# A change to a kernel

A Trainium2 kernel in raw Bass. Each change is traced through the code before it is run; then its result is given, and at the end why.

## The inputs

From the reference program:

~~~python
D_MODEL = 1024
BATCH = 1
SEQ = 512
DEPTH = 2
DEC_BATCH = 8
DEC_SEQ = 8
PAST_LEN = 256
PAGE_SIZE = 128
HEAD_DIM = 64
CONV_K = 4
RMS_EPS = 1e-6
MLP_HIDDEN = 4 * D_MODEL
QUERY_BLOCK = 128
N_AB = (DEPTH + 1) // 2
N_CD = DEPTH // 2
SSM_HEADS = D_MODEL // 64
SSM_HEAD_DIM = 64
SSM_INNER = SSM_HEADS * SSM_HEAD_DIM
SSM_GROUPS = 2
SSM_STATE = 128
SSM_CONV_DIM = SSM_INNER + 2 * SSM_GROUPS * SSM_STATE
SSM_CHUNK = 128
NSA_HEADS = D_MODEL // 64
NSA_KV_HEADS = 2
NSA_REP = NSA_HEADS // NSA_KV_HEADS
NSA_BLOCK = 64
NSA_TOPK = 16
NSA_WINDOW = 512
NSA_CMP_HIDDEN = 256
GDN_HEADS = D_MODEL // 128
GDN_HEAD_DIM = 128
GDN_WIDTH = GDN_HEADS * GDN_HEAD_DIM
GDN_CHUNK = 64
DIL_PATTERNS = ((128, 1), (512, 4), (2048, 16))
DIL_GROUPS = len(DIL_PATTERNS)
DIL_HEADS_PER_GROUP = 8
AB_IN = SSM_INNER + SSM_CONV_DIM + SSM_HEADS + NSA_HEADS * HEAD_DIM + 6 * NSA_KV_HEADS * HEAD_DIM + 3 * NSA_HEADS
AB_MIX = SSM_INNER + NSA_HEADS * HEAD_DIM
NEG = -1e30
~~~

The reference program's inputs, by name, type and shape:

~~~text
x_prompt: float32 [1, 512, 1024]
x_sample: float32 [8, 8, 1024]
cache_ssm_conv: float32 [1, 8, 3, 1536]
state_ssm: float32 [1, 8, 16, 64, 128]
cache_nsa_kv: float32 [1, 20, 128, 4, 2, 64]
cache_nsa_win_kv: float32 [1, 8, 256, 2, 2, 64]
cache_gdn_conv: float32 [1, 8, 3, 3072]
state_gdn: float32 [1, 8, 8, 128, 128]
cache_dil0_kv: float32 [1, 8, 128, 2, 8, 64]
cache_dil1_kv: float32 [1, 8, 256, 2, 8, 64]
cache_dil2_kv: float32 [1, 8, 256, 2, 8, 64]
page_table: int32 [8, 2]
norm_mix_pre: float32 [2, 1024]
norm_mix_post: float32 [2, 1024]
norm_mlp_pre: float32 [2, 1024]
norm_mlp_post: float32 [2, 1024]
mlp_w1: float32 [2, 1024, 4096]
mlp_w2: float32 [2, 4096, 1024]
ab_w_in: float32 [1, 1024, 4416]
ab_w_out: float32 [1, 2048, 1024]
ssm_conv_w: float32 [1, 4, 1536]
ssm_conv_b: float32 [1, 1536]
ssm_dt_bias: float32 [1, 16]
ssm_a_log: float32 [1, 16]
ssm_d: float32 [1, 16]
ssm_norm_w: float32 [1, 1024]
nsa_pe_k: float32 [1, 64, 64]
nsa_pe_v: float32 [1, 64, 64]
nsa_ck_w1: float32 [1, 4096, 256]
nsa_ck_w2: float32 [1, 256, 64]
nsa_cv_w1: float32 [1, 4096, 256]
nsa_cv_w2: float32 [1, 256, 64]
cd_w_in: float32 [1, 1024, 8720]
cd_w_out: float32 [1, 1536, 1024]
gdn_conv_w: float32 [1, 4, 3072]
gdn_dt_bias: float32 [1, 8]
gdn_a_log: float32 [1, 8]
gdn_norm_w: float32 [1, 128]
~~~

## The kernel

This version passes the check below. Parts that the changes do not touch are left out, as marked.

~~~python
from contextlib import ExitStack, contextmanager
import numpy as np
import concourse.bass as bass
from concourse import mybir
F32 = mybir.dt.float32
F32R = mybir.dt.float32r
I32 = mybir.dt.int32
ALU = mybir.AluOpType
ACT = mybir.ActivationFunctionType
AX = mybir.AxisListType
P = 128
D = 1024
KT = D // P
# ... lines 14 to 18 left out
TOK = SEQ + TS
HALF = TOK // 2
# ... lines 21 to 29 left out
SH = 16
SCONV = 1536
NH = 16
REP = 8
# ... lines 34 to 41 left out
SBLK = PAST // HD
# ... lines 43 to 57 left out
class Chain:
    def __init__(self, eng, sem):
        self.eng, self.sem, self.n = eng, sem, 0
# ... lines 61 to 94 left out
    K.at = {}
# ... lines 96 to 162 left out
    K.chunks = plan
    K.end, K.split_at, K.split_chunks = [], [], []
# ... lines 165 to 171 left out
    K.hi_sent = K.lo_sent = 0
    wide = set()
    for layer in range(2):
        wide |= set(range(K.at["mix", layer] + 6, K.at["mlp", layer] + 4 * MLP_ROUNDS))
    wide |= set(range(K.at["gz"], K.at["gz"] + 3))
    K.high_slot, K.high_free, held = [], [], {}
# ... lines 178 to 231 left out
    act.activation(ss, ss, ACT.Ln, scale=1.0 / n, bias=K.eps[0:ss.shape[0], :]).then_inc(link, 1)
    act.wait_ge(link, 1)
    return act.activation(ss, ss, ACT.Exp, scale=-0.5)
def half_of(b):
    return slice(b * HALF, (b + 1) * HALF)
# ... lines 237 to 360 left out
def wide_matmuls(K, pe, W, t, bank, half, ks=range(KT // 2)):
# ... lines 362 to 381 left out
def project(nc, K, name, units, masks=None, sync=None, early=(), ahead=0, wide_ahead=0):
# ... lines 383 to 455 left out
def initialise(nc, K):
    with ExitStack() as ctx:
        def tmp(name, shape, dt=I32):
            return ctx.enter_context(nc.sbuf_tensor(name, shape, dt))
# ... lines 460 to 468 left out
        with stage(nc, "iota_done", "dve_link", "x_zero") as (block, iota_done, dve_link, x_zero):
# ... lines 470 to 483 left out
            def _(pool):
                pool.memset(K.eps[:], EPS).then_inc(x_zero, 1)
                pool.memset(K.ones[:], 1.0).then_inc(x_zero, 1)
# ... lines 487 to 526 left out
class SampleMasks:
    def __init__(self, nc, ctx, rows, groups):
        self.rows, self.groups = rows, groups
        self.own, self.own2, self.own3 = (ctx.enter_context(nc.sbuf_tensor(f"i{rows}_own{i}", [P, 15, NS], I32)) for i in range(3))
        self.step = ctx.enter_context(nc.sbuf_tensor(f"i{rows}_row", [P, 1], I32))
        self.drawn, self.link = (ctx.enter_context(nc.semaphore(f"{n}{rows}")) for n in ("own_drawn", "own_link"))
# ... lines 533 to 560 left out
class LevelMasks:
    def __init__(self, nc, ctx):
        self.diff, self.xr, self.fi, self.pi, self.t1, self.t2, self.lo = (
            ctx.enter_context(nc.sbuf_tensor(f"l_{n}", [P, P], I32)) for n in ("diff", "xr", "fi", "pi", "t1", "t2", "lo"))
        self.drawn, self.link = (ctx.enter_context(nc.semaphore(n)) for n in ("level_drawn", "level_link"))
# ... lines 566 to 580 left out
class DilatedMasks:
    def __init__(self, nc, ctx):
        def tmp(name, shape):
            return ctx.enter_context(nc.sbuf_tensor(f"j_{name}", shape, I32))
        self.diff, self.t1, self.t2 = (tmp(n, [P, P]) for n in ("diff", "t1", "t2"))
        self.step, self.half = tmp("step", [P, 1]), tmp("half", [P, 1])
        self.key, self.kd, self.kd2 = (tmp(n, [P, PAST]) for n in ("key", "kd", "kd2"))
        self.hm = tmp("hm", [P, 2])
        self.sample = SampleMasks(nc, ctx, 1, ((0, 1), (1, 4), (2, 16)))
        self.drawn, self.link = (ctx.enter_context(nc.semaphore(n)) for n in ("dil_drawn", "dil_link"))
# ... lines 591 to 647 left out
def project_conv(nc, K, name, first, n_ch, HW, bias, SX, keep, work, state, qk=None, decays=None, ahead=0, levels=None):
# ... lines 649 to 654 left out
    before = K.end[first - 1] if first else 0
# ... lines 656 to 663 left out
    with stage(nc, f"{name}_raw", f"{name}_kept", f"{name}_tap", f"{name}_conv",
# ... lines 665 to 689 left out
        def _(pe):
# ... lines 691 to 695 left out
            for u in range(ahead // 2, n_ch + n_more):
# ... lines 697 to 702 left out
                if 0 <= u - 4 < n_sums:
# ... lines 704 to 708 left out
                    pe.matmul(K.PS[:, 7, 0:TS], K.ones[:], qk.RS[:, i, SEQ:TOK], start=True, stop=True).then_inc(summed, 1)
# ... lines 710 to 730 left out
        def roots(act, i0):
            logs_and_exps(act)
            for i in (i0, i0 + 2):
                x = qk.RS[:, i:i + 2, :]
                act.activation(x, x, ACT.Ln, scale=1.0, bias=K.eps[:]).then_inc(logged, 1)
            for i in (i0, i0 + 2):
                x = qk.RS[:, i:i + 2, :]
                act.wait_ge(logged, i // 2 + 1)
                act.activation(x, x, ACT.Exp, scale=-0.5).then_inc(rooted, 1)
        @block.scalar
        def _(act):
            if c:
                act.copy(in_halves(c.DTT[:, 0:TOK]), K.PS[0:SH, 6:8, 0:HALF]).then_inc(dt_out, 1)
            for u in range(n_ch):
# ... lines 745 to 752 left out
                act.copy(XC[:, u % 2, CONVK - 1:CONVK - 1 + HALF], K.PS[:, b, 0:HALF]).then_inc(raw_ready, 1)
                act.copy(XC[:, u % 2, CONVK - 1 + HALF:PW], K.PS[:, b + 1, 0:SEQ - HALF]).then_inc(raw_ready, 1)
                act.copy(s[:, :, CONVK - 1:], K.PS[:, b + 1, SEQ - HALF:HALF].rearrange("p (b s) -> p b s", b=NB)).then_inc(raw_ready, 1)
# ... lines 756 to 762 left out
                if 0 <= u - 1 < n_sums:
                    act.wait_ge(silu_done, u)
                    act.activation(qk.RS[:, u - 1, :], SX[:, u - 1, 0:TOK], ACT.Square).then_inc(squared, 1)
# ... lines 766 to 768 left out
                if c and u == 1:
                    act.wait_ge(exp_in, 1)
                    act.activation(c.sm[0][:], c.sm[0][:], ACT.Exp, scale=-1.0).then_inc(exp_out, 1)
# ... lines 772 to 855 left out
def units_ahead(K, pe, W, halves, pair=None):
# ... lines 857 to 877 left out
def ssm(nc, K, HW, rowp):
    NCH = SCONV // P
    with ExitStack() as ctx:
        def sb(name, shape):
            return ctx.enter_context(nc.sbuf_tensor(name, shape, F32))
# ... lines 883 to 903 left out
def ssd_tiles(nc, K, SX, Y, dt, la, dlast, acs, eacs, rowp, h0a):
    with ExitStack() as ctx:
        def sb(name, shape):
            return ctx.enter_context(nc.sbuf_tensor(name, shape, F32))
# ... lines 908 to 921 left out
        with ExitStack() as c2:
            UL = low[:, 0:1024].rearrange("p (s h n) -> p s h n", s=2, h=4)
            M = low[:, 1024:5120].rearrange("p (s h n) -> p s h n", s=2, h=SH)
            CB = c2.enter_context(nc.sbuf_tensor("d_CB", [P, 2, P], F32))
            ehl = c2.enter_context(nc.sbuf_tensor("d_ehl", [P, 2, SH], F32))
            with stage(nc, "tr_done", "x_copied", "ul_ready", "yd_ready", "tok_ready", "cb_done", "cb_masked", "r_done", "r_read",
# ... lines 928 to 1039 left out
                def _(act):
                    def rows(t):
# ... lines 1042 to 1045 left out
                        act.copy(xtok, K.PSF[:, 0:D]).then_inc(x_copied, 1)
                    def exps(t, hq):
# ... lines 1048 to 1050 left out
                        act.activation(m, m, ACT.Exp, scale=-1.0).then_inc(m_exp, 1)
                    def decay_masks(t):
                        for hq in range(4):
# ... lines 1054 to 1061 left out
                            act.activation(ehl[:, t % 2, 4 * hq:4 * hq + 4], R[:, :, P - 1], ACT.Exp).then_inc(r_read, 1)
# ... lines 1063 to 1071 left out
                def _(dve):
# ... lines 1073 to 1095 left out
                    def outputs(t):
# ... lines 1097 to 1100 left out
                        dve.tensor_tensor(Y[:, t, :], K.PSF[:, 2560:2560 + D], YD[:], ALU.add).then_inc(diag_read, 1)
# ... lines 1102 to 1106 left out
                    def state(t):
                        if t == 0:
                            dve.wait_ge(s_done, t + 1)
                            dve.tensor_copy(H[:], K.PSF[:, 1536:1536 + D]).then_inc(h_ready, 1)
                        else:
                            do(dve.tensor_tensor(heads(H[:]), heads(H[:]), bc(ehl[:, t % 2, :], 2, HD), ALU.mult))
                            dve.wait_ge(s_done, t + 1)
                            dve.tensor_tensor(H[:], H[:], K.PSF[:, 1536:1536 + D], ALU.add).then_inc(h_ready, 1)
# ... lines 1115 to 1135 left out
def ssd_sample(nc, K, Y, la, eacs, xdw, Btok, H, tmp, h0T, CTm, low, h0, request_state, chunk):
    HP = SH // 2
    GROUPS = 4
    with ExitStack() as ctx:
# ... lines 1140 to 1144 left out
        with stage(nc, "lax_ready", "bm_ready", "turned", "t_copied", "yoff_done", "cd_mm", "cd_ready", "s_mm", "s_read",
# ... lines 1146 to 1151 left out
            def _(act):
                for b in range(NB):
# ... lines 1154 to 1157 left out
                    if b == 0:
                        act.wait_ge(cd_mm, 1)
                        act.activation(cdv[:].rearrange("p q b -> p (q b)"), K.PS[:, 6, 0:HP * NB],
                                       ACT.Exp).then_inc(cd_ready, 1)
# ... lines 1162 to 1313 left out
def ssm_norm(nc, K, Y, chunk):
    with ExitStack() as ctx:
        SQ = ctx.enter_context(nc.sbuf_tensor("n_sq", [P, D], F32))
        ss = ctx.enter_context(nc.sbuf_tensor("n_ss", [P, TT], F32))
        nw = ctx.enter_context(nc.sbuf_tensor("n_w", [P, KT], F32))
        with stage(nc, "sq_done", "rs_link", "rs_done", "h_ready", "t_done", "yt_copied", "nw_in") as (
# ... lines 1320 to 1327 left out
            def _(act):
# ... lines 1329 to 1331 left out
                for t in range(TT):
                    if t:
                        act.wait_ge(sq_done, t)
                    act.activation(SQ[:], Y[:, t, :], ACT.Square, accum_out=ss[:, t:t + 1]).then_inc(sq_done, 1)
                inv_rms(act, K, ss[:], D, sq_done, TT, rs_link).then_inc(rs_done, 1)
                split_high(K, act, chunk + 1)
            @block.vector
            def _(dve):
                dve.wait_ge(rs_done, 1)
                dve.wait_ge(nw_in, 16)
                for t in range(TT + 1):
                    if t < TT:
                        dve.tensor_scalar(Y[:, t, :], Y[:, t, :], ss[:, t:t + 1], None, ALU.mult).then_inc(h_ready, 1)
# ... lines 1345 to 1368 left out
def nsa(nc, K):
    with ExitStack() as ctx:
        def sb(name, shape):
            return ctx.enter_context(nc.sbuf_tensor(name, shape, F32))
# ... lines 1373 to 1432 left out
        with ExitStack() as c2:
            pe_rows = c2.enter_context(nc.sbuf_tensor("a_pe", [32, 2, P], F32))
            w2 = c2.enter_context(nc.sbuf_tensor("a_w2", [P, 2, 2, HD], F32))
            rows = [c2.enter_context(nc.sbuf_tensor("a_rows", [P, 4096], F32)),
# ... lines 1437 to 1441 left out
def nsa_compress(nc, K, chunk, rows, pe_rows, w2, QT, KV, KTT, KCT, VC, VCZ, PCT, GT):
# ... lines 1443 to 1452 left out
    S = work[:, 1024:1536].rearrange("p (t h n) -> p t h n", t=NT, h=NH)
# ... lines 1454 to 1456 left out
    with stage(nc, "pe_turned", "k_turned", "k_copied", "turned", "t_copied", "hid_silu", "hid_turned", "hid_copied", "out_mm",
# ... lines 1458 to 1464 left out
        def _(act):
            def hidden(kv):
                act.wait_ge(K.mm, K.end[chunk + 4 * kv + 3])
# ... lines 1468 to 1472 left out
            act.activation(flat, flat, ACT.Exp, scale=SCALE).then_inc(exp_done, 1)
# ... lines 1474 to 1545 left out
        def _(dve):
# ... lines 1547 to 1572 left out
            for t in range(NT):
                ps = K.PS[:, 2, t * P:(t + 1) * P].rearrange("p (m g n) -> p g m n", m=REP, g=2)
# ... lines 1575 to 1603 left out
def nsa_prompt(nc, K, QT, KV, KTT, VCZ, PCT, GT, VC, GS):
    units = [(m, i, j) for m in range(REP) for i in range(NT) for j in range(2)]
    N = len(units)
    with ExitStack() as ctx:
        def sb(name, shape):
            return ctx.enter_context(nc.sbuf_tensor(name, shape, F32))
# ... lines 1610 to 1614 left out
        with stage(nc, "s_mm", "nm_ready", "exp_done", "r_ready", "p_even", "p_odd", "turned", "t_act", "t_dve", "pv_done",
# ... lines 1616 to 1697 left out
            def _(act):
# ... lines 1699 to 1704 left out
                for u in range(N):
# ... lines 1706 to 1711 left out
                    for g in range(2):
                        act.wait_ge(nm_ready, 2 * u + g + 1)
                        act.activation(E[:, u % 3, g, 0:L], E[:, u % 3, g, 0:L], ACT.Exp, scale=-1.0,
                                       bias=mx[:, u % 3, g:g + 1], accum_out=sm[:, u % 3, g:g + 1]).then_inc(exp_done, 1)
# ... lines 1716 to 1772 left out
def nsa_sample(nc, K, KV, KTT, KCT, GS):
# ... lines 1774 to 1777 left out
    with ExitStack() as ctx:
        def sb(name, shape):
            return ctx.enter_context(nc.sbuf_tensor(name, shape, F32))
# ... lines 1781 to 1790 left out
        with stage(nc, "k_turned", "k_copied", "c_mm", "c_ready", "c_exp", "s_mm", "nm_ready", "exp_done", "p_ready",
# ... lines 1792 to 1798 left out
            def _(pe):
# ... lines 1800 to 1812 left out
                def scores(b):
# ... lines 1814 to 1817 left out
                    for j, (new, old) in enumerate(((0, NS), (PAST, 0))):
                        bank = 2 + 2 * (b % 2) + j
                        pe.matmul(K.PS[:, bank, new:new + NS], request_queries(KV, b), KTT[:, j, t0:t0 + NS], start=True, stop=True)
                        pe.matmul(K.PS[:, bank, old:old + PAST], request_queries(KV, b), KTb[:, b % 2, j * PAST:(j + 1) * PAST],
# ... lines 1822 to 1856 left out
            def _(act):
# ... lines 1858 to 1863 left out
                for b in range(NB):
# ... lines 1865 to 1868 left out
                    for j in range(2):
                        act.wait_ge(nm_ready, 2 * b + j + 1)
                        act.activation(E[:, b % 4, cols[j]], E[:, b % 4, cols[j]], ACT.Exp, scale=-1.0, bias=mx[:, b, j:j + 1],
                                       accum_out=sm[:, b, j:j + 1]).then_inc(exp_done, 1)
                    if b == 0:
                        act.wait_ge(c_ready, 1)
                        act.activation(Pc[:], Pc[:], ACT.Exp, scale=SCALE).then_inc(c_exp, 1)
            @block.vector
            def _(dve):
# ... lines 1878 to 1886 left out
                def compressed_front():
                    dve.wait_ge(c_mm, 1)
                    ps = K.PS[:, 6, 256:256 + NB * SBLK].rearrange("p (b n) -> p b n", b=NB)
                    do(dve.tensor_reduce(mc[:], ps, AX.X, ALU.max))
                    dve.tensor_tensor(Pc[:], ps, bc(mc[:], 2, SBLK), ALU.subtract).then_inc(c_ready, 1)
# ... lines 1892 to 1918 left out
                for s in range(NB + 2):
# ... lines 1920 to 1925 left out
                    if s == 1:
                        compressed_back()
                    if 1 <= s <= NB:
                        back(s - 1)
# ... lines 1930 to 1937 stand in the diff
RS1, RS2 = (1, 3), (2, 4)
def chain_ones1(K, pe, C, b, need):
    pe.wait_ge(C.ss1, need)
    pe.matmul(K.PS[:, C.bank + b, 0:HALF], K.ones[:], K.SS1[:, b, :], start=True, stop=True).then_inc(C.ones, 1)
def chain_ones2(K, pe, C, b):
    pe.wait_ge(C.ss2, 7 * (b + 1))
    pe.matmul(K.PS[:, C.bank + b, 0:HALF], K.ones[:], K.SS2[:, b, :], start=True, stop=True).then_inc(C.ones, 1)
def chain_rms(K, act, C, b, n):
    rs = K.PS[:, C.bank + b, 0:HALF]
    act.wait_ge(C.ones, n)
    act.activation(rs, rs, ACT.Ln, scale=1.0 / D, bias=K.eps[:]).then_inc(C.link, 1)
# ... lines 1949 to 1971 stand in the diff
        act.wait_ge(C.x_new, i + 1)
        if i >= 4:
            j, kk = (i - 4) // KT, (i - 4) % KT
            act.wait_ge(C.ss2, 7 * j + max(kk, 1))
        act.activation(K.SQ2[:, i % 4, :], K.XT[:, k, half_of(b)], ACT.Square).then_inc(C.sq2, 1)
def chain_add(K, pool, C, b, ks=range(1, KT)):
# ... lines 1978 to 1985 left out
def chain_h(K, dve, C, b):
    x = half_of(b)
    dve.wait_ge(C.rs, RS2[b])
    dve.wait_ge(C.x_new, KT * (b + 1))
    for k in range(KT):
        dve.scalar_tensor_tensor(K.HT[:, k, x], K.XT[:, k, x], K.normT[:, C.pre, k:k + 1], K.PS[:, C.bank + b, 0:HALF],
                                 ALU.mult, ALU.mult).then_inc(C.h, 1)
def chain_high(K, act, C, b):
    x = half_of(b)
    for k in range(KT):
        act.wait_ge(C.h, KT * b + k + 1)
        act.copy(K.HH[:, k, x], K.HT[:, k, x]).then_inc(C.hh, 1)
def chain_low(K, pool, C, b):
    x = half_of(b)
    for k in range(KT):
        pool.wait_ge(C.hh, KT * b + k + 1)
        pool.tensor_tensor(K.HTr[:, k, x], K.HT[:, k, x], K.HH[:, k, x].bitcast(F32), ALU.subtract).then_inc(C.hl, 1)
def half_product(K, pe, out, wh, wl, c, b, C=None):
    x = half_of(b)
    n = 0
    for k in range(KT):
        if C is not None:
# ... lines 2008 to 2012 left out
def first_pair(K, pe, outs, wh, wl, C):
    x = half_of(0)
# ... lines 2015 to 2026 left out
def layer_tail(nc, K, layer, parts):
    NC, NA = len(parts), sum(parts)
    mix, up0 = K.at["mix", layer], K.at["mlp", layer]
    order = mlp_order()
    LAST = MLP_ROUNDS - 1
    before = K.end[mix - 1]
    pieces = [(o, None) for o in range(6)] + [(o, b) for b in range(2) for o in (6, 7)]
# ... lines 2034 to 2039 left out
    final_mm = K.end[up0 + 2 * order.index((False, LAST - 1))]
    def up_at(r, j):
        first = K.end[up0 + 2 * order.index((True, r)) - 1]
        return first + (4 + j if r == 0 else j) + 1
    def down_at(r, o):
        return K.end[up0 + 2 * order.index((False, r)) - 1] + o + 1
    with ExitStack() as ctx:
        def sb(name, shape, dt=F32):
            return ctx.enter_context(nc.sbuf_tensor(f"lt{layer}_{name}", shape, dt))
        def high_low(name, shape):
            at = -(-nc.sbuf_base // 32) * 32
# ... lines 2051 to 2061 stand in the diff
        def whole(r, j):
            return K.YT[:, 8 * (r % 2) + j + 4, 0:TOK]
        with stage(nc, "a_high", "a_low", "x_back", "relu_done", "sq_done", "high_done", "low_done", "acc_done", "z_out",
                   "turned", "y_act", "y_dve") as (
                block, a_high, a_low, x_back, relu_done, sq_done, high_done, low_done, acc_done, z_out,
# ... lines 2067 to 2073 stand in the diff
                if layer:
                    sp.dma_start(K.XT[:, :, 0:TOK], K.x_mid).then_inc(x_back, 16)
                fill_ring(K, sp, up0 + 2 * len(order) - 1 + RING)
                if layer == 0:
                    sp.wait_ge(Z.x_new, 2 * KT)
                    sp.dma_start(K.x_mid, K.XT[:, :, 0:TOK]).then_inc(K.x_in, 16)
# ... lines 2080 to 2088 left out
            def _(pe):
                def mix_product(o, b, c, W, first):
                    k0, kt = sum(parts[:c]), parts[c]
                    wh, wl = W
                    col, x = slice((o % 2) * P, (o % 2 + 1) * P), half_of(b)
                    for k in range(kt):
# ... lines 2095 to 2097 left out
                        for m, (w, y) in enumerate(((wh, AH), (wh, K.YTr), (wl, AH))):
                            last = pe.matmul(K.PS[:, 2 * (o % 3) + b, 0:HALF], w[:, k, col], y[:, k0 + k, x],
                                             start=(c == 0 and k == 0 and m == 0),
                                             stop=(c == NC - 1 and k == kt - 1 and m == 2), skip_group_check=True)
                    return last
                for q in range(3):
                    for c in range(NC):
# ... lines 2105 to 2111 stand in the diff
                                last.then_inc(K.mm, 1)
                        if c < NC - 1:
                            last.then_inc(K.mm, 1)
                for b in range(2):
                    for c in range(NC):
# ... lines 2117 to 2123 stand in the diff
                            if b == 1 and o == 6 and c == 0:
                                chain_ones1(K, pe, A, 0, 8)
                chain_ones2(K, pe, A, 0)
                chain_ones1(K, pe, A, 1, 10)
                first_pair(K, pe, [K.PS[:, j, 0:HALF] for j in range(2)], *split_wait(K, pe, up0), A)
                for j, b in up_halves[2:]:
# ... lines 2130 to 2132 left out
                    half_product(K, pe, K.PS[:, j, 0:HALF], wh, wl, slice((j % 2) * P, (j % 2 + 1) * P), b,
# ... lines 2134 to 2136 left out
                def up(r):
                    for half in range(2):
                        wh, wl = split_wait(K, pe, up0 + 2 * order.index((True, r)) + half)
                        for j in range(2):
# ... lines 2141 to 2143 left out
                            for b in range(2):
                                last = half_product(K, pe, K.PS[:, 2 * (u % 2) + b, 0:HALF], wh, wl, c, b)
# ... lines 2146 to 2150 left out
                def down(r):
                    pe.wait_ge(high_done, 4 * (r + 1))
                    pe.wait_ge(low_done, 4 * (r + 1))
                    for half in range(1 if r == LAST - 1 else 2):
                        wh, wl = split_wait(K, pe, up0 + 2 * order.index((False, r)) + half)
                        for o in range(4 * half, 4 * half + 4):
# ... lines 2157 to 2159 left out
                            for b in range(2):
                                last = down_product(r, o, half_of(b), K.PS[:, 4 + 2 * (v % 2) + b, 0:HALF], wh, wl)
# ... lines 2162 to 2166 left out
                for i, (r, o, b) in enumerate(final):
# ... lines 2168 to 2174 left out
                    down_product(r, o, half_of(b), K.PS[:, 4 + i % 4, 0:HALF], *Ws[n]).then_inc(K.mm, 1)
                    if (r, o, b) == (LAST - 1, KT // 2, 1):
                        chain_ones1(K, pe, Z, 0, KT)
                if layer == 0:
                    chain_ones2(K, pe, Z, 0)
                    chain_ones1(K, pe, Z, 1, 2 * KT)
                    pe.wait_ge(acc_done, final_acc + 22)
                    first_pair(K, pe, [K.PS[:, z_banks[i], 0:HALF] for i in range(2)], *split_wait(K, pe, gz), Z)
                    for i, (j, b) in enumerate(z_halves):
                        if i < 2:
# ... lines 2185 to 2192 stand in the diff
                        if (j, b) == (3, 0):
                            chain_ones2(K, pe, Z, 1)
                    for j in (6, 7):
                        if j == 6:
                            wh, wl = split_wait(K, pe, gz + 3)
                        pe.wait_ge(z_out, 2 * j - 4)
                        for b in range(2):
                            last = half_product(K, pe, K.PS[:, 4 + 2 * (j % 2) + b, 0:HALF], wh, wl,
                                                slice((j % 2) * P, (j % 2 + 1) * P), b)
                        last.then_inc(K.mm, 1)
                else:
                    chain_ones1(K, pe, Z, 1, 2 * KT)
                    for t, n in TILES:
                        pe.wait_ge(Z.x_new, KT if t < 2 else 2 * KT)
# ... lines 2207 to 2209 left out
                        for k in range(KT):
                            o = 2048 + (t % 2) * D + k * P
                            last = pe.transpose(K.PSF[0:n, o:o + P], K.XT[:, k, t * P:t * P + n], K.ident[:])
                        last.then_inc(turned, 1)
            @block.scalar
            def _(act):
# ... lines 2216 to 2218 left out
                    split_high(K, act, mix + c)
                    for k in range(k0, k0 + kt):
                        act.copy(AH[:, k, :], K.YT[:, k, 0:TOK]).then_inc(a_high, 1)
                    k0 += kt
# ... lines 2223 to 2238 stand in the diff
                    else:
                        split_high(K, act, mix + (e // 2 + 1) * NC + NC - 1)
                    piece(e)
                split_high(K, act, up0)
                piece(6)
                piece(7)
                chain_rms(K, act, A, 0, 1)
# ... lines 2246 to 2253 left out
                def relu_half(j, b):
                    act.wait_ge(K.mm, K.end[up0 - 1] + 4 * b + j + 1)
                    act.activation(whole(0, j)[:, half_of(b)], K.PS[:, j, 0:HALF], ACT.Relu).then_inc(relu_done, 1)
                relu_half(0, 0)
                relu_half(1, 0)
                chain_rms(K, act, A, 1, 4)
# ... lines 2260 to 2280 left out
                                act.wait_ge(K.mm, down_at(r - 2, KT - 1))
                            act.activation(in_halves(whole(r, j)), both_halves(K, u % 2), ACT.Relu).then_inc(relu_done, 1)
                            if j % 2 == 0:
                                ahead(2 * i + half + 2)
# ... lines 2285 to 2293 stand in the diff
                if layer == 0:
                    chain_square(K, act, Z, 0, (0, 1))
                    for i in range(KT):
                        square_acc(KT + i)
                        if i + 2 < KT:
                            chain_square(K, act, Z, 0, (i + 2,))
# ... lines 2300 to 2302 left out
                    chain_rms_both(K, act, Z)
                    chain_high(K, act, Z, 0)
                    split_high(K, act, gz + 2)
                    chain_square(K, act, Z, 1, range(8))
                    chain_rms(K, act, Z, 1, 4)
                    chain_high(K, act, Z, 1)
                    for i, (j, b) in enumerate(z_halves):
                        act.wait_ge(K.mm, z_first + i + 1)
                        act.activation(K.YT[:, j, half_of(b)], K.PS[:, z_banks[i], 0:HALF], ACT.Silu).then_inc(z_out, 1)
# ... lines 2312 to 2314 left out
                    for j in (6, 7):
                        act.wait_ge(K.mm, z_first + j + 7)
                        b = 4 + 2 * (j % 2)
                        act.activation(in_halves(K.YT[:, j, 0:TOK]), K.PS[:, b:b + 2, 0:HALF], ACT.Silu).then_inc(z_out, 1)
                else:
                    for i in range(KT):
                        square_acc(KT + i)
                    chain_rms(K, act, Z, 1, 2)
                    for t, n in TILES:
                        act.wait_ge(turned, t + 1)
                        o = 2048 + (t % 2) * D
                        act.copy(YO[0:n, t, 0:512], K.PSF[0:n, o:o + 512]).then_inc(y_act, 1)
            @block.gpsimd
            def _(pool):
# ... lines 2329 to 2334 left out
                if layer == 0:
                    split_low(K, pool, gz - 1)
                    chain_add(K, pool, Z, 0)
                    split_low(K, pool, gz + 1)
                    chain_low(K, pool, Z, 0)
                    split_low(K, pool, gz + 2)
                    chain_low(K, pool, Z, 1)
                    split_low(K, pool, gz + 4)
                    pool.wait_ge(Z.hl, 2 * KT)
# ... lines 2344 to 2347 left out
            def _(dve):
                for k in range(NA):
                    dve.wait_ge(a_high, k + 1)
                    dve.tensor_tensor(K.YTr[:, k, 0:TOK], K.YT[:, k, 0:TOK], AH[:, k, :].bitcast(F32), ALU.subtract).then_inc(a_low, 1)
# ... lines 2352 to 2366 stand in the diff
                    dve.wait_ge(x_back, 16)
                chain_x(K, dve, A, 0, (0, 1))
                chain_x(K, dve, A, 0, (2, 3))
                sum_piece(8)
# ... lines 2371 to 2377 left out
                for i, (up, r) in enumerate(order):
# ... lines 2379 to 2388 left out
                    elif r < LAST:
                        for o in range(KT // 2 if r == LAST - 1 else KT):
# ... lines 2391 to 2393 left out
                            acc, ps = in_halves(ACC[:, o, :]), K.PS[:, b:b + 2, 0:HALF]
                            if r == 0:
                                dve.tensor_copy(acc, ps).then_inc(acc_done, 1)
                            else:
                                dve.wait_ge(acc_done, v + 1 - KT)
                                dve.tensor_tensor(acc, acc, ps, ALU.add).then_inc(acc_done, 1)
                def add_final(i):
                    r, o, b = final[i]
                    acc = ACC[:, o, half_of(b)]
                    dve.wait_ge(K.mm, final_mm + i + 1)
                    if r == LAST and o >= KT // 2:
                        dve.wait_ge(acc_done, final_acc + final.index((LAST - 1, o, b)) + 1)
                    else:
                        dve.wait_ge(acc_done, KT * r - KT + o + 1)
                    dve.tensor_tensor(acc, acc, K.PS[:, 4 + i % 4, 0:HALF], ALU.add).then_inc(acc_done, 1)
# ... lines 2409 to 2415 stand in the diff
                        dve.wait_ge(Z.ss1, i)
                        dve.tensor_tensor(K.SS1[:, b, :], K.SS1[:, b, :], sq, ALU.add).then_inc(Z.ss1, 1)
                for i, (r, o, b) in enumerate(final):
                    add_final(i)
# ... lines 2420 to 2422 left out
                    elif (o, b) == (KT // 2, 1):
                        sum_last(KT - 1)
                    if KT + 6 <= i < 2 * KT + 6:
                        chain_x(K, dve, Z, 0, (i - KT - 6,))
# ... lines 2427 to 2438 stand in the diff
                        dve.wait_ge(turned, t + 1)
                        o = 2048 + (t % 2) * D + 512
                        dve.tensor_copy(YO[0:n, t, 512:D], K.PSF[0:n, o:o + 512]).then_inc(y_dve, 1)
def gdn_cols(p):
    return [(i * 512, i * GW + p * 512, 512) for i in range(3)]
def gdn(nc, K):
    with ExitStack() as ctx:
        def sb(name, shape):
            return ctx.enter_context(nc.sbuf_tensor(name, shape, F32))
        C = Ctx()
        C.beta, C.gcum, C.dl, C.beg, C.g = (sb(f"g_{n}", [P, TT, GH]) for n in ("beta", "gc", "dl", "beg", "g"))
        C.nw = sb("g_nw", [P, 1])
# ... lines 2451 to 2454 left out
        K.QE = nc.alloc_sbuf_tensor_at("g_QE", [P, 2, 2, TOK], F32, offset=Q_HOME)
# ... lines 2456 to 2476 left out
def gdn_scalars(nc, K, chunk, C, HW):
    U = TT * GH
    with ExitStack() as ctx:
        def sb(name, shape):
            return ctx.enter_context(nc.sbuf_tensor(name, shape, F32))
# ... lines 2482 to 2489 left out
        with stage(nc, "rows_in", "conv_in", "conv_turned", "padded", "ba_out", "ba_turned", "exp_in", "exp_out", "g_ready", "cum_mm",
# ... lines 2491 to 2503 left out
            def _(act):
# ... lines 2505 to 2509 left out
                act.wait_ge(K.mm, K.end[chunk])
                act.copy(in_halves(BAT[:, 0:TOK]), K.PS[0:2 * GH, 4:6, 0:HALF]).then_inc(ba_out, 1)
# ... lines 2512 to 2515 left out
                act.activation(rowp[:, 0, :], rowp[:, 0, :], ACT.Exp).then_inc(exp_out, 1)
                act.wait_ge(exp_in, 1)
                act.activation(sm[0][:], sm[0][:], ACT.Exp, scale=-1.0).then_inc(exp_out, 1)
                split_high(K, act, chunk + 2)
                act.wait_ge(cum_out, 1)
                act.activation(dlf, dlf, ACT.Exp).then_inc(exp_out, 1)
                act.activation(eg[:], gcf, ACT.Exp).then_inc(exp_out, 1)
            @block.tensor
            def _(pe):
# ... lines 2525 to 2538 left out
                for t in range(TT):
                    pe.matmul(cum[:, t * GH:(t + 1) * GH], K.U5[:, t, :], C.g[:, t, :], start=True, stop=True)
                    last = pe.matmul(total[:, t * GH:(t + 1) * GH], K.ones[:] if t < NT else K.B8[:], C.g[:, t, :],
# ... lines 2542 to 2566 left out
def gdn_norm(nc, K, C, SX, high, N, h0, chunk):
# ... lines 2568 to 2570 left out
    with stage(nc, "squared", "summed", "logged", "rs_ready", "gated", "used") as (
# ... lines 2572 to 2580 left out
        def _(pe):
            W = split_wait(K, pe, chunk)
            units_ahead(K, pe, W, ((0, 0),))
            for i in range(N):
                pe.wait_ge(squared, i + 1)
                pe.matmul(K.PS[:, 4 + i, :], K.ones[:], RS[:, i, 0:SEQ], start=True, stop=True)
                pe.matmul(K.PS[:, 3, i * TS:(i + 1) * TS], K.ones[:], RS[:, i, SEQ:TOK], start=True, stop=True).then_inc(summed, 1)
            units_ahead(K, pe, W, ((0, 1), (1, 0)))
        @block.scalar
        def _(act):
            logs_and_exps(act)
            for i in range(N):
                act.activation(RS[:, i, :], tiles[i], ACT.Square).then_inc(squared, 1)
            act.wait_ge(summed, N)
            act.activation(RS[:, :, 0:SEQ], K.PS[:, 4:4 + N, :], ACT.Ln, scale=1.0 / P, bias=K.eps[:])
            act.activation(RS[:, :, SEQ:TOK], K.PS[:, 3, 0:N * TS].rearrange("p (s n) -> p s n", s=N), ACT.Ln,
                           scale=1.0 / P, bias=K.eps[:]).then_inc(logged, 1)
            act.wait_ge(logged, 1)
            for i in range(N):
                act.activation(RS[:, i, :], RS[:, i, :], ACT.Exp, scale=-0.5).then_inc(rs_ready, 1)
# ... lines 2601 to 2611 left out
def gdn_pair(nc, K, C, SX, bigs, S, pair, h_base, chunk):
# ... lines 2613 to 2624 left out
        b.S = S[:, heads[a], :]
# ... lines 2626 to 2630 left out
        b.bank = 4 * a
        b.A = K.PSF[:, 2048 * a:2048 * a + TP]
# ... lines 2633 to 2649 left out
    PE, AC, DV, PO = at
    with stage(nc, "pe_0", "pe_1", "act_0", "act_1", "dve_0", "dve_1", "pool_0", "pool_1", "s0_in", "dve_link") as (
# ... lines 2652 to 2694 left out
        def _(act):
            if pair == 0:
                act.preload_act_table(ACT.Exp)
            for a, b in enumerate(B):
                act.wait_ge(dves[a], DV["DT"])
                act.activation(b.E, b.A, ACT.Exp).then_inc(acts[a], 1)
                act.activation(b.DT, b.DT, ACT.Exp).then_inc(acts[a], 1)
# ... lines 2702 to 2730 left out
            for a, b in enumerate(B):
                f = K.PSF[:, 2048 * a + o:2048 * a + o + 512]
                act.wait_ge(pes[a], PE["svt"])
                act.copy(b.VN4, K.PS[0:TS, b.bank + 1, 0:P]).then_inc(acts[a], 1)
# ... lines 2735 to 2741 left out
        def _(dve):
# ... lines 2743 to 2788 left out
            for a, b in enumerate(B):
                dve.wait_ge(pes[a], PE["ss"])
# ... lines 2791 to 2793 left out
        def _(pe):
# ... lines 2795 to 2805 left out
            for a, b in enumerate(B):
                wide(a, b.A, K.ones[:], b.UG).then_inc(pes[a], 1)
                wide(a, b.Bp, K.ones[:], b.IB).then_inc(pes[a], 1)
# ... lines 2809 to 2873 left out
            for a, b in enumerate(B):
                pe.wait_ge(acts[a], AC["VT"])
                pe.wait_ge(dves[a], DV[("S", NT - 1)])
                pe.transpose(K.PS[0:TS, b.bank + 1, 0:P], b.TM[:, SEQ:TOK], K.ident[:]).then_inc(pes[a], 1)
# ... lines 2878 to 2889 left out
def dilated(nc, K):
    HP = DH // 2
    with ExitStack() as ctx:
        def sb(name, shape):
            return ctx.enter_context(nc.sbuf_tensor(name, shape, F32))
        K.MS = sb("MS", [P, OLD])
        K.HM = sb("HM", [P, 2])
# ... lines 2897 to 2924 left out
def dilated_keys(nc, K, chunk, KD, KS):
# ... lines 2926 to 2932 left out
    with stage(nc, "k_rows", "k_sums", "turned", "k_copied") as (block, k_rows, k_sums, turned, k_copied):
# ... lines 2934 to 2988 left out
        def _(act):
            for i, (g, t) in enumerate(units):
# ... lines 2991 to 2995 left out
                act.wait_ge(K.mm, K.end[chunk + 2 * g] + i % TT + 1)
# ... lines 2997 to 2999 left out
        def _(dve):
            def sums(i):
                g, t = units[i]
                dve.wait_ge(K.mm, K.end[chunk + 2 * g] + 1)
# ... lines 3004 to 3013 left out
def dilated_prompt_heads(nc, K, q_tiles, KD, V, spare):
# ... lines 3015 to 3022 left out
    with ExitStack() as ctx:
        nm = ctx.enter_context(nc.sbuf_tensor("f_nm", [P, 3, 2], F32))
        sm = ctx.enter_context(nc.sbuf_tensor("f_sm", [P, 3, 2], F32))
# ... lines 3026 to 3164 left out
def dilated_sample(nc, K, q_tiles, KD, V, spare):
# ... lines 3166 to 3174 left out
    with ExitStack() as ctx:
        mx = ctx.enter_context(nc.sbuf_tensor("v_mx", [P, 2], F32))
        sm = ctx.enter_context(nc.sbuf_tensor("v_sm", [P, 2], F32))
# ... lines 3178 to 3342 left out
def build(nc, K, upto=99):
    SPENT.clear()
    with ExitStack() as ctx:
        def sb(name, shape, dt=F32):
            return ctx.enter_context(nc.sbuf_tensor(name, shape, dt))
        def sem(name):
            return ctx.enter_context(nc.semaphore(name))
        K.n_phys = K.nsa_kv.shape[1]
        K.PS = ctx.enter_context(nc.psum_tensor("PS", [P, 8, 512], F32))
        K.PSF = K.PS[:].rearrange("p b n -> p (b n)")
# ... lines 3353 to 3355 left out
        K.X = sb("X", [P, KT * TP])
        K.XT = K.X[:].rearrange("p (k n) -> p k n", k=KT)
        K.HF, K.HH = sb2("HH", [P, KT, TP])
        K.HT, K.HTr = sb2("HT", [P, KT, TP])
        K.YT, K.YTr = sb2("YT", [P, 16, TP])
        K.WR, K.WRr = sb2("WR", [P, RING, KT * CW])
        K.WH = sb("WH", [P, HIGHS, KT * CW], F32R)
        K.eps = sb("eps", [P, 1])
        K.normT = sb("normT", [P, 8, KT])
        K.ident, K.ones, K.B8, K.CM = (sb(n, [P, P]) for n in ("ident", "ones", "B8", "CM"))
        UN = sb("UN", [P, 2 * TT * P])
        K.U5, K.NM5 = (UN[:, i * TT * P:(i + 1) * TT * P].rearrange("p (t n) -> p t n", t=TT) for i in range(2))
        K.MJ = UN[:]
        K.CV, K.CN = sb("CV", [P, NT, NBLK]), sb("CN", [P, NT, NBLK])
        K.R8, K.SELH = sb("R8", [8, P]), sb("SELH", [P, NH])
        K.SELC, K.SELT = sb("SELC", [P, NB, TS]), sb("SELT", [P, NB])
        K.MO = sb("MO", [P, 3, 15, NS])
        K.w_landed = [sem(f"w_landed{i}") for i in range(RING)]
        K.x_in, K.small_in, K.past_in, K.kept, K.state_out, K.weights_in = (
            sem(n) for n in ("x_in", "small_in", "past_in", "kept", "state_out", "weights_in"))
        K.n_weights_in = 0
        K.mm, K.hi, K.lo, K.upper_out = (sem(n) for n in ("mm", "hi", "lo", "upper_out"))
        K.n_upper_out = 0
        K.keys_out = [sem(f"keys_out{i}") for i in range(4)]
        K.request_in = sem("request_in")
        K.h0_in = [sem(f"h0_in{i}") for i in range(2)]
        K.rows_in, K.mlp_in, K.gates_in = sem("rows_in"), sem("nsa_mlp_in"), sem("gates_in")
        K.old_keys, K.old_values = ([sem(f"old_{n}{i}") for i in range(3)] for n in ("keys", "values"))
        K.n_state_out, K.n_keys_out = 0, [0] * 4
        K.issued = 0
        plan_chunks(K)
        K.x_mid = nc.dram_tensor("x_mid", (P, KT, TOK), F32).ap()
        K.table = sb("table", [1, NB * PAGES], I32)
        K.table_in = sem("table_in")
        YTF = K.YT[:].rearrange("p k n -> p (k n)")
        K.conv_rows, K.norm_rows = YTF[:, KT * TP:KT * TP + SCONV], YTF[0:8 * KT, KT * TP + SCONV:KT * TP + SCONV + P]
# ... lines 3392 to 3442 left out
    K = Ctx()
# ... lines 3444 to 3447 left out
     K.gdn_dt_bias, K.gdn_a_log, K.gdn_norm_w) = (i[n] for n in _INS)
    K.dil = (d0, d1, d2)
# ... lines 3450 to 3452 left out
    K.o_dil_p, K.o_dil_s = (p0, p1, p2), (s0, s1, s2)
    K.past = nc.dram_tensor("past_rows", (NB, PAST, 4 * 2 * HD), F32).ap()
    K.gate_rows = nc.dram_tensor("gate_rows", (TS, 3 * NH), F32).ap()
# ... lines 3456 to 3458 left out
~~~

## The check

Each version is built for the chip and then run in the instruction-level simulator with its race detector on. The run must end, and the outputs must be finite and agree with the reference within bounds. A version can fail by a data race, a semaphore race, a deadlock, NaN or inf, wrong values, a read of memory that it has not written, or a refusal by the build. The simulator fills memory that was never written with NaN and refuses most reads of bytes that still belong to an earlier tile.

## Change 1, to the kernel above

~~~diff
--- before.py
+++ after.py
@@ -1930,8 +1930,8 @@
                     if s >= 2:
                         y(s - 2)
 class Norms:
-    def __init__(self, nc, ctx, name, M, post, pre, bank):
-        self.M, self.post, self.pre, self.bank = M, post, pre, bank
+    def __init__(self, nc, ctx, name, M, post, pre, bank, scratch):
+        self.M, self.post, self.pre, self.bank, self.scratch = M, post, pre, bank, scratch
         (self.sq1, self.ss1, self.ones, self.link, self.rs, self.scaled, self.x_new, self.sq2, self.ss2, self.h,
          self.hh, self.hl) = (ctx.enter_context(nc.semaphore(f"{name}_{s}")) for s in (
              "sq1", "ss1", "ones", "link", "rs", "scaled", "x_new", "sq2", "ss2", "h", "hh", "hl"))
@@ -1949,23 +1949,21 @@
     act.wait_ge(C.link, n)
     act.activation(rs, rs, ACT.Exp, scale=-0.5).then_inc(C.rs, 1)
 def chain_rms_both(K, act, C):
-    rs = [K.PS[:, C.bank + b, 0:HALF] for b in range(2)]
-    for b in range(2):
-        act.wait_ge(C.ones, 2 + b)
-        act.activation(rs[b], rs[b], ACT.Ln, scale=1.0 / D, bias=K.eps[:]).then_inc(C.link, 1)
-    act.wait_ge(C.link, 3)
-    for b in range(2):
-        act.activation(rs[b], rs[b], ACT.Exp, scale=-0.5).then_inc(C.rs, 1)
+    chain_rms(K, act, C, 0, 2)
+    chain_rms(K, act, C, 1, 3)
 def chain_x(K, dve, C, b, ks, n=None):
     x = half_of(b)
     dve.wait_ge(C.rs, RS1[b] if n is None else n)
+    def scaled(k):
+        return K.PS[:, C.scratch[b][k % len(C.scratch[b])], 0:HALF]
     for k in ks:
-        m = C.M[:, k, x]
-        dve.scalar_tensor_tensor(m, m, K.normT[:, C.post, k:k + 1], K.PS[:, C.bank + b, 0:HALF], ALU.mult,
-                                 ALU.mult).then_inc(C.scaled, 1)
+        if KT * b + k >= len(C.scratch[b]):
+            dve.wait_ge(C.x_new, KT * b + k + 1 - len(C.scratch[b]))
+        dve.scalar_tensor_tensor(scaled(k), C.M[:, k, x], K.normT[:, C.post, k:k + 1], K.PS[:, C.bank + b, 0:HALF],
+                                 ALU.mult, ALU.mult).then_inc(C.scaled, 1)
     for k in ks:
         dve.wait_ge(C.scaled, KT * b + k + 1)
-        dve.tensor_tensor(K.XT[:, k, x], K.XT[:, k, x], C.M[:, k, x], ALU.add).then_inc(C.x_new, 1)
+        dve.tensor_tensor(K.XT[:, k, x], K.XT[:, k, x], scaled(k), ALU.add).then_inc(C.x_new, 1)
 def chain_square(K, act, C, b, ks):
     for k in ks:
         i = KT * b + k
@@ -2051,11 +2049,13 @@
             return sb(name, shape, F32R), nc.alloc_sbuf_tensor_at(f"lt{layer}_{name}f", shape, F32, offset=at)
         K.WX = sb("WX", [P, 2, KT * CW], F32R)
         AH, ACC = high_low("AH", [P, NA, TOK])
-        SQ1 = sb("SQ1", [P, 2, 2, HALF])
         K.SS1, K.SS2 = sb("SS1", [P, 2, HALF]), sb("SS2", [P, 2, HALF])
         K.SQ2 = sb("SQ2", [P, 4, HALF])
-        A = Norms(nc, ctx, f"mid{layer}", K.HT, 4 + 2 * layer, 2 * layer + 1, 6)
-        Z = Norms(nc, ctx, f"end{layer}", ACC, 5 + 2 * layer, 2, 0)
+        A = Norms(nc, ctx, f"mid{layer}", K.HT, 4 + 2 * layer, 2 * layer + 1, 6, ((4, 5), (4, 5)))
+        Z = Norms(nc, ctx, f"end{layer}", ACC, 5 + 2 * layer, 2, 0, ((1,), (2, 3)))
+        def piece_banks(e):
+            o, b = pieces[e]
+            return K.PS[:, 2 * (o % 3):2 * (o % 3) + 2, 0:HALF] if b is None else K.PS[:, 2 * (o % 3) + b, 0:HALF]
         def hidden(r, j):
             o = 8 * (r % 2) + j
             return K.YTr[:, o, 0:TOK], K.YTr[:, o + 4, 0:TOK]
@@ -2067,7 +2067,7 @@
                 turned, y_act, y_dve):
             gz = K.at["gz"]
             z_first = K.end[gz - 1]
-            z_banks = (4, 5, 6, 7, 2, 3) * 2
+            z_banks = (4, 5, 6, 7) * 3
             YO = K.HT[:].rearrange("p k n -> p (k n)").rearrange("p (t d) -> p t d", t=TT)
             @block.sync
             def _(sp):
@@ -2105,7 +2105,7 @@
                         W = split_wait(K, pe, mix + q * NC + c)
                         for o in (2 * q, 2 * q + 1):
                             if c == 0 and o >= 3:
-                                pe.wait_ge(A.sq1, o - 2)
+                                pe.wait_ge(A.ss1, o - 2)
                             for b in range(2):
                                 last = mix_product(o, b, c, W, o == 0)
                             if c == NC - 1:
@@ -2117,7 +2117,7 @@
                         W = split_wait(K, pe, mix + 3 * NC + c)
                         for o in (6, 7):
                             if c == 0:
-                                pe.wait_ge(A.sq1, o - 2)
+                                pe.wait_ge(A.ss1, o - 2)
                             last = mix_product(o, b, c, W, False)
                             if c == NC - 1 or (b == 1 and o == 7):
                                 last.then_inc(K.mm, 1)
@@ -2185,8 +2185,8 @@
                             continue
                         if i < 4:
                             pe.wait_ge(acc_done, final_acc + 21 + i)
-                        elif i >= 6:
-                            pe.wait_ge(z_out, i - 5)
+                        else:
+                            pe.wait_ge(z_out, i - 3)
                         wh, wl = split_wait(K, pe, gz + j // 2)
                         half_product(K, pe, K.PS[:, z_banks[i], 0:HALF], wh, wl, slice((j % 2) * P, (j % 2 + 1) * P), b,
                                      Z if j == 0 else None).then_inc(K.mm, 1)
@@ -2223,16 +2223,12 @@
                 def piece(e):
                     o, b = pieces[e]
                     act.wait_ge(K.mm, mo_at[e])
-                    if e >= 2:
-                        act.wait_ge(A.ss1, e - 1)
+                    ps = piece_banks(e)
                     if b is None:
-                        ps = K.PS[:, 2 * (o % 3):2 * (o % 3) + 2, 0:HALF]
                         act.copy(in_halves(K.HT[:, o, 0:TOK]), ps)
-                        act.activation(SQ1[:, e % 2], ps, ACT.Square).then_inc(A.sq1, 1)
                     else:
-                        ps = K.PS[:, 2 * (o % 3) + b, 0:HALF]
                         act.copy(K.HT[:, o, half_of(b)], ps)
-                        act.activation(SQ1[:, e % 2, b, :], ps, ACT.Square).then_inc(A.sq1, 1)
+                    act.activation(ps, ps, ACT.Square).then_inc(A.sq1, 1)
                 for e in range(6):
                     if e % 2 == 0:
                         split_high(K, act, mix + (e // 2 + 1) * NC)
@@ -2285,9 +2281,9 @@
                 def square_acc(i):
                     o, b = i % KT, i // KT
                     act.wait_ge(acc_done, final_acc + final.index((LAST, o, b)) + 1)
-                    if i >= 4:
-                        act.wait_ge(Z.ss1, i - 3)
-                    act.activation(SQ1[:, (i % 4) // 2, i % 2, :], ACC[:, o, half_of(b)], ACT.Square).then_inc(Z.sq1, 1)
+                    if i >= 2:
+                        act.wait_ge(Z.ss1, i - 1)
+                    act.activation(K.PS[:, 2 + i % 2, 0:HALF], ACC[:, o, half_of(b)], ACT.Square).then_inc(Z.sq1, 1)
                 for i in range(KT):
                     square_acc(i)
                 chain_rms(K, act, Z, 0, 1)
@@ -2352,15 +2348,12 @@
                 def sum_piece(e):
                     o, b = pieces[e]
                     dve.wait_ge(A.sq1, e + 1)
-                    if b is None:
-                        if o == 0:
-                            dve.tensor_copy(K.SS1[:], SQ1[:, 0]).then_inc(A.ss1, 1)
-                        else:
-                            dve.wait_ge(A.ss1, e)
-                            dve.tensor_tensor(K.SS1[:], K.SS1[:], SQ1[:, e % 2], ALU.add).then_inc(A.ss1, 1)
+                    ss = K.SS1[:] if b is None else K.SS1[:, b, :]
+                    if o == 0:
+                        dve.tensor_copy(ss, piece_banks(e)).then_inc(A.ss1, 1)
                     else:
                         dve.wait_ge(A.ss1, e)
-                        dve.tensor_tensor(K.SS1[:, b, :], K.SS1[:, b, :], SQ1[:, e % 2, b, :], ALU.add).then_inc(A.ss1, 1)
+                        dve.tensor_tensor(ss, ss, piece_banks(e), ALU.add).then_inc(A.ss1, 1)
                 for e in range(8):
                     sum_piece(e)
                 if layer:
@@ -2409,7 +2402,7 @@
                 def sum_last(i):
                     o, b = i % KT, i // KT
                     dve.wait_ge(Z.sq1, i + 1)
-                    sq = SQ1[:, (i % 4) // 2, i % 2, :]
+                    sq = K.PS[:, 2 + i % 2, 0:HALF]
                     if o == 0:
                         dve.tensor_copy(K.SS1[:, b, :], sq).then_inc(Z.ss1, 1)
                     else:
@@ -2427,12 +2420,14 @@
                 sum_last(2 * KT - 1)
                 if layer == 0:
                     chain_h(K, dve, Z, 0)
+                    dve.wait_ge(Z.ss1, 2 * KT)
                     for k in range(0, KT, 2):
                         chain_x(K, dve, Z, 1, (k, k + 1))
                         chain_add(K, dve, Z, 1, range(max(k - 2, 1), k))
                     chain_add(K, dve, Z, 1, (6, 7))
                     chain_h(K, dve, Z, 1)
                 else:
+                    dve.wait_ge(Z.ss1, 2 * KT)
                     for k in range(0, KT, 2):
                         chain_x(K, dve, Z, 1, (k, k + 1), 2)
                     for t, n in TILES:
~~~

### Trace

1. Hunks in order.
 - `Norms` gains `scratch`.
 - `chain_rms_both` becomes two `chain_rms` calls with n = 2 and 3.
 - `chain_x` writes its scaled product to PSUM scratch banks and waits on `x_new` before reuse.
 - `SQ1` is removed, scratch banks are given for `A` ((4,5) both halves) and `Z` ((1,), (2,3)), and `piece_banks` is added.
 - `z_banks` goes from `(4, 5, 6, 7, 2, 3) * 2` to `(4, 5, 6, 7) * 3`.
 - The mix product waits on `A.ss1` in place of `A.sq1`, twice.
 - The z loop waits `z_out >= i - 3` from i = 4.
 - `piece` squares in place in PSUM and drops its `A.ss1` wait.
 - `square_acc` writes bank `2 + i % 2` with a wait `Z.ss1 >= i - 1`.
 - `sum_piece` and `sum_last` read PSUM.
 - The DVE tail adds `Z.ss1 >= 2 * KT` in both layers.

2. `chain_rms_both`. Does splitting it change counts? Before it, one `chain_rms(Z, 0, 1)` leaves `link` = 1 and `rs` = 1. The first call waits ones 2, raises link to 2, waits 2, and raises rs to 2. The second does the same with 3. The later `chain_rms(K, act, Z, 1, 4)` waits for 4. `RS1 = (1, 3)` and `RS2 = (2, 4)` still match.

3. `chain_x` operands. `scalar_tensor_tensor` reads `C.M` (SBUF), a pointer scalar, and one PSUM tensor, and writes fp32 to PSUM. The add reads `XT` and one PSUM tensor. The Trainium skill's PSUM page allows at most one PSUM tensor input for VectorE; each instruction has one.

4. `chain_x` self-wait. For `A`, b = 0, pair (2, 3): k = 2 waits `x_new >= 1` and k = 3 waits 2, both raised by pair (0, 1). For b = 1, k = 0 waits 7. For `Z`, b = 0, calls carry one k: k = 1 waits 1, k = 7 waits 7. For `Z`, b = 1, the pairs run with two banks. None of the printed calls waits on its own second loop. The remaining `A` calls lie in omitted lines.

5. Mix banks. Tiles o and o+3 share banks 2*(o%3) and the next. o = 3 waits `A.ss1 >= 1` (sum of piece 0), o = 5 waits 3, o = 6 waits 4 (piece 3, banks 0 and 1), o = 7 waits 5 (piece 4, banks 2 and 3). `sum_piece(e)` waits `sq1 >= e + 1`, and that square follows the copy of the same bank in the scalar queue, which is FIFO. The removed `A.ss1` wait guarded `SQ1` only; the bank now waits for DVE through PE. This reuse is ordered.

6. Banks 4 and 5 as `A` scratch. Their last mix use is piece 5, summed by DVE before `chain_x`. The next PE write there is `down(0)`, behind `high_done >= 4`, which follows relu of both halves and so both `chain_h`. First use of banks 0 and 1 by `first_pair` follows `chain_ones1(K, pe, A, 1, 10)`, so all ten sums are over.

7. `square_acc`, banks 2 and 3. i = 2 waits `ss1 >= 1`, so `sum_last(0)` has read bank 2; i = 8 waits 7; i = 15 waits 14. The last up products in those banks were read by relu, and `square_acc` waits for `acc_done`, which comes after those relus through DVE and PE. Adjacent trips use different banks, so ACT and DVE do not meet in one.

8. `Z` scratch bank 1 for b = 0, also the bank of `chain_ones1(K, pe, Z, 1, 2 * KT)`. Can PE write it too early? The last scaled read (k = 7, at i = 21) precedes `sum_last(2 * KT - 1)` in the DVE queue, and PE waits for that sum's increment, the 16th of `ss1`. Ordered in both layers. Banks 2 and 3 for b = 1 begin after `dve.wait_ge(Z.ss1, 2 * KT)`.

9. z loop, layer 0, first trips. Halves 0 and 1 take banks 4 and 5 after `acc_done >= final_acc + 22` (finals 20 and 21). Halves 2 and 3 take 6 and 7 after counts 23 and 24. i = 4 goes back to bank 4 and waits `z_out >= 1`. ACT gives that after `chain_rms(K, act, Z, 1, 4)`, which needs `chain_ones2(K, pe, Z, 1)`, issued after half (3, 0). In ascending order (3, 0) is i = 3, so the increment comes in time; the definition of `z_halves` is left out.

10. z loop, last trips. i = 8 takes bank 4 after z_out 5, i = 9 bank 5 after 6, i = 10 bank 6 after 7, i = 11 bank 7 after 8. ACT's `act.wait_ge(K.mm, z_first + j + 7)` is 13 for j = 6, so twelve halves precede it.

11. Tiles j = 6, 7. They write `K.PS[:, 4 + 2 * (j % 2) + b, 0:HALF]`: banks 4, 5 for j = 6 and 6, 7 for j = 7. Does their wait fit the new map? The line `pe.wait_ge(z_out, 2 * j - 4)` is untouched: 8 and 10. Under the old map halves 6, 7 were last in banks 4, 5 and halves 8, 9 last in 6, 7, so 8 and 10 were exact; halves 10, 11 sat in banks 2, 3. Under the new map banks 4, 5 last hold halves 8, 9, needing z_out 10, and banks 6, 7 hold 10, 11, needing 12. For j = 6 the wait of 8 was already met at i = 11.

12. Could another line order it? `split_wait(K, pe, gz + 3)` waits for weights, whose high split ACT issues at an unprinted point. It would cover these reads only if placed after silu of half 9 or later for j = 6, and after half 11 for j = 7. No printed line puts it there. Otherwise PE may start j = 6 with `start` in bank 4 while ACT has yet to read half 8 there. ACT's silu of half 8 waits only for `mm`, which PE has already raised. Nothing printed orders that read before the write; this is a WAR race, and a PE write with an ACT read in one bank, which the PSUM page calls a collision.

13. Forecast. Between engines, the square and scratch moves are each covered by a wait. The shortened `z_banks` leaves the tail's wait two increments short for both j = 6 and j = 7, in layer 0. The detector should report a data race on banks 4 to 7 between PE and ACT. The residual doubt is the omitted ACT lines around the split of gz + 3.

Verdict before the run: it fails with a data race (chance of passing: 13 in 100).

### Result

The version failed with a data race.

~~~text
PsumBankConflict: PSUM bank conflict (core 0): PE WRITE(PS) and the earlier Activation READ(PS) both use PSUM bank 5, partitions 0-31, and nothing orders them: the earlier instruction is Activation instruction #734 and engine PE is only synchronized with Activation instructions through #733.
Prior Instruction I-12964 : ACT Activation wait:S[mm]>=205 out=[dt.float32@YT_set+2208:[[10240, 128], [1, 288]]] in=[dt.float32@PS_set+2560:[[4096, 128], [1, 288]], 0, 1, 0] func=ActivationFunctionType.Silu  update:S[z_out_7756]++1
Current Instruction I-12373 :  PE Matmult out=[dt.float32@PS_set+2560:[[4096, 128], [1, 288]]] in=[dt.float32r@HHr_49_set+288:[[5120, 128], [1, 288]], dt.float32r@WH_set:[[4352, 128], [1, 128]]] start_tensor_calc=True stop_tensor_calc=False tile_size=(128, 128) tile_position=(0, 0) 
~~~

## Trying a fix

Steps 11 and 12 found this. `PS_set+2560` is bank 5, `YT_set+2208` is half (3, 1), and the PE write is j = 6, b = 1. Activation #734 lies past #733, so the untouched `2 * j - 4` must become `2 * j - 2` for both tiles.

~~~diff
--- before.py
+++ after.py
@@ -2196,5 +2196,5 @@
                         if j == 6:
                             wh, wl = split_wait(K, pe, gz + 3)
-                        pe.wait_ge(z_out, 2 * j - 4)
+                        pe.wait_ge(z_out, 2 * j - 2)
                         for b in range(2):
                             last = half_product(K, pe, K.PS[:, 4 + 2 * (j % 2) + b, 0:HALF], wh, wl,
~~~

The waits become 10 and 12, the counts after the last reads of banks 4, 5 and of banks 6, 7. All twelve halves precede j = 6 in the PE queue, so ACT can raise both counts from products already issued. A deadlock would need an omitted ACT line inside that loop to wait for j = 6, which is unlikely. A later fault in layer 1 could still show, but its waits recount correctly. Chance of passing: 88 in 100.

The patched version passed the check.

The pass confirms that waits of 10 and 12 order tiles 6 and 7 without a deadlock; the patched version was not run on a chip. The patch cures the fault and waits for the last reader of each tile's two banks. As before, one wait serves both banks, so the write to the first bank also waits for the read of the second. The patch keeps the whole change. No run tested tile 7's wait alone. The forecast guessed at left-out ACT lines when it weighed a deadlock.

## Why change 1 failed

The Trainium skill's PSUM page decides the case: a TensorE write and a ScalarE read in one bank and quadrant collide, unarbitrated. Before the change, halves 6 to 9 held these banks last, so waits of 8 and 10 were exact; after it, halves 8 to 11 do. By that page an overlap raises `PSUM_COLLISION` and the colliding read mostly returns wrong data (not run on a chip here).

The trace in hindsight. The forecast was right, and step 11 decided it by setting the untouched waits 8 and 10 against the needed 10 and 12.

Step 12 supposes PE may start "in bank 4 while ACT has yet to read half 8 there", and step 13 expects the race "on banks 4 to 7". The message has PE synchronized through #733, and half 8 precedes #734 on ACT's queue, so bank 4 was covered. The first conflict is half 9 in bank 5. Likely the left-out `split_high` for gz + 3, which step 12 named as a doubt, sits between those two halves.

Step 9's order of `z_halves` was assumed; half (3, 1) in bank 5 agrees with it. Tile 7's short wait was not reached in the failing run; the patched version waits 12 there.

To carry over. When a change remaps which PSUM banks a loop uses, recompute the waits of later code that writes the same banks under its own formula, from the last use of each bank under the new map.
